# A change to a kernel

A Trainium2 kernel in raw Bass. Each change is traced through the code before it is run; then its result is given, and at the end why.

## The inputs

From the reference program:

~~~python
D_MODEL = 1024
BATCH = 1
SEQ = 512
DEPTH = 2
CTX_LEN = 256
GRID_W = 64
N_POOL_GROUPS = 4
POOL_GROUP = 128
POOL_WIDTH = N_POOL_GROUPS * POOL_GROUP
POOL_WINDOWS = (2, 4, 8, 16)
GLA_HEADS = 4
GLA_DK = 64
GLA_DV = 128
GLA_KW = GLA_HEADS * GLA_DK
GLA_VW = GLA_HEADS * GLA_DV
GATE_RANK = 16
GATE_TAU = 16.0
CHUNK = 64
D_FF = 2816
N_MOD = 9
EPS = 1e-6
OFF_K = 0
OFF_V = OFF_K + GLA_KW
OFF_AF = OFF_V + GLA_VW
OFF_AB = OFF_AF + GATE_RANK
OFF_Q = OFF_AB + GATE_RANK
OFF_R = OFF_Q + GLA_KW
OFF_POOL = OFF_R + GLA_VW
OFF_GP = OFF_POOL + POOL_WIDTH
OFF_GG = OFF_GP + D_MODEL
IN_COLS = OFF_GG + D_MODEL
kernel_name = "hybrid_pool_gla_macaron_dit"
_drawn_inputs = setup_inputs
def setup_inputs(seed: int = 0) -> dict:
    key = jax.random.key(seed)
    ks = jax.random.split(key, 24)
    f32 = jnp.float32
    L = DEPTH
    def nrm(k, shape, fan):
        return jax.random.normal(k, shape, f32) * (fan ** -0.5)
    def near_one(k, shape):
        return 1.0 + 0.02 * jax.random.normal(k, shape, f32)
    def small(k, shape, s):
        return s * jax.random.normal(k, shape, f32)
    return {
        "x": jax.random.normal(ks[0], (BATCH, SEQ, D_MODEL), f32),
        "c": jax.random.normal(ks[1], (BATCH, D_MODEL), f32),
        "ctx": jax.random.normal(ks[2], (BATCH, CTX_LEN, D_MODEL), f32),
        "c_ctx": jax.random.normal(ks[3], (D_MODEL,), f32),
        "w_mod": nrm(ks[4], (L, D_MODEL, N_MOD * D_MODEL), D_MODEL),
        "b_mod": small(ks[5], (L, N_MOD * D_MODEL), 0.02),
        "norm_w": near_one(ks[6], (L, 3, D_MODEL)),
        "ffn1_up": nrm(ks[7], (L, D_MODEL, 2 * D_FF), D_MODEL),
        "ffn1_down": nrm(ks[8], (L, D_FF, D_MODEL), D_FF),
        "w_in": nrm(ks[9], (L, D_MODEL, IN_COLS), D_MODEL),
        "w_af_up": nrm(ks[10], (L, GATE_RANK, GLA_KW), GATE_RANK),
        "b_af": small(ks[11], (L, GLA_KW), 0.1),
        "w_ab_up": nrm(ks[12], (L, GATE_RANK, GLA_KW), GATE_RANK),
        "b_ab": small(ks[13], (L, GLA_KW), 0.1),
        "gla_norm_w": near_one(ks[14], (L, GLA_DV)),
        "pool_w": nrm(ks[15], (L, N_POOL_GROUPS, POOL_GROUP, POOL_GROUP), POOL_GROUP),
        "pool_scale": near_one(ks[16], (L, POOL_WIDTH)),
        "w_br_pool": nrm(ks[17], (L, POOL_WIDTH, D_MODEL), POOL_WIDTH),
        "w_br_gla": nrm(ks[18], (L, GLA_VW, D_MODEL), GLA_VW),
        "w_out": nrm(ks[19], (L, D_MODEL, D_MODEL), D_MODEL),
        "ffn2_up": nrm(ks[20], (L, D_MODEL, 2 * D_FF), D_MODEL),
        "ffn2_down": nrm(ks[21], (L, D_FF, D_MODEL), D_FF),
        "final_norm_w": near_one(ks[22], (D_MODEL,)),
    }
def setup_inputs(seed=0):
    import zlib
    import numpy as np
    out = dict(_drawn_inputs(seed))
    spreads = {}
    factors = {'b_af': 3.124, 'b_ab': 3.597, 'gla_norm_w': 8.0, 'pool_scale': 6.014, 'final_norm_w': 2.82}
    for name, (base, spread) in spreads.items():
        noise = np.random.default_rng([zlib.crc32(name.encode()), seed]).standard_normal(out[name].shape)
        drawn = base * np.exp(spread * noise) if base else spread * noise
        out[name] = __import__('jax').numpy.asarray(drawn.astype(out[name].dtype))
    for name, factor in factors.items():
        out[name] = (out[name] * factor).astype(out[name].dtype)
    return out
~~~

## The kernel

This version passes the check below. Parts that the changes do not touch are left out, as marked.

~~~python
from contextlib import ExitStack
import numpy as np
import concourse.bass as bass
from concourse import mybir
P = 128
D = 1024
SEQ = 512
CTX = 256
NT = SEQ + CTX
DEPTH = 2
GRID_W = 64
GRID_H = SEQ // GRID_W
# ... lines 13 to 22 left out
N_MOD = 9
# ... lines 24 to 33 left out
DC = D // P
NCH = NT // CHUNK
NBLK = NT // P
XBLK = SEQ // P
MODC = N_MOD * DC
MODJ = MODC // 2
# ... lines 40 to 46 stand in the diff
F32R = mybir.dt.float32r
U8 = mybir.dt.uint8
ALU = mybir.AluOpType
ACT = mybir.ActivationFunctionType
ds = bass.ds
ROW_BMOD, ROW_NORM = 0, MODC
ROW_BAF = ROW_NORM + 3 * DC
ROW_BAB = ROW_BAF + 2
# ... lines 55 to 59 left out
BOTH = ((0, SEQ), (SEQ, CTX))
LATENT = ((0, SEQ),)
LATENT_HALVES = ((0, SEQ // 2), (SEQ // 2, SEQ // 2))
def make_plan():
    plan, unit, pair, job = [], 0, 0, START_JOBS
    def add(kind, layer, pairs, ffn=0, third=0, jobs=0, units=None, parts=BOTH, ahead=None):
        nonlocal unit, pair, job
        units = 2 * pairs if units is None else units
        plan.append(dict(kind=kind, layer=layer, ffn=ffn, third=third, unit=unit, pair=pair, parts=parts, ahead=ahead,
                         pairs=pairs, units=units, job=job if plan else job - 2, jobs=jobs))
        unit, pair, job = unit + units, pair + pairs, job + jobs
# ... lines 71 to 79 left out
    for layer in range(DEPTH):
        for ffn in range(2):
            first = layer == 0 and ffn == 0
# ... lines 83 to 87 left out
            jobs = []
# ... lines 89 to 108 left out
UNIT_JOBS = {3: ("z", 0), 4: ("z", 1), 5: ("z", 2), 6: ("z", 3), 7: ("vt", 0), 8: ("vt", 1)}
# ... lines 110 to 116 left out
def gla_slot(l, kind, pr=0, i=0):
# ... lines 118 to 130 left out
def parts_of(kind, layer, what=None):
# ... lines 132 to 136 left out
def build(nc, t):
    plan = make_plan()
    ctx = ExitStack()
    def sem(name):
        return ctx.enter_context(nc.semaphore(name))
    def sb(name, shape, dt=F32):
        return ctx.enter_context(nc.sbuf_tensor(name, shape, dt))
# ... lines 144 to 147 left out
    modv = sb("modv", [P, 2 * DEPTH * MODC])
    vecs = sb("vecs", [P, 2, P])
    ident = sb("ident", [P, P])
    ones = sb("ones", [P, P])
    masks = sb("masks", [P, 2, 2 * P], U8)
    gate = sb("gate", [P, 2 * DC])
# ... lines 154 to 159 stand in the diff
            self.stack, self.n = ExitStack(), 0
        def __call__(self, name, shape, dt=F32):
            return self.stack.enter_context(nc.sbuf_tensor(name, shape, dt))
        def skip(self, kib, name):
            return self(name, [P, kib * 256])
        def done(self):
            self.stack.close()
    lay = Layout()
# ... lines 168 to 175 left out
    lay.done()
    lay = Layout()
    first_mod = lay("first_mod", [P, START_JOBS - 2, DC, 2 * P])
# ... lines 179 to 185 stand in the diff
    ssq = lay("ssq", [P, NT])
    sq = lay("sq", [P, 2, NT])
    htmp = lay("htmp", [P, 2, NT])
    stmp = lay("stmp", [P, 2, NT])
# ... lines 190 to 195 stand in the diff
    whi_more = lay("whi_more", [P, 2, DC, P], F32R)
    wlo_more = lay("wlo_more", [P, 2, DC, P], F32R)
    lay.done()
    lay = Layout()
    lay.skip(48, "pad_proj")
# ... lines 201 to 214 left out
    lay = Layout()
# ... lines 216 to 225 left out
    lay = Layout()
# ... lines 227 to 231 left out
    lay = Layout()
# ... lines 233 to 235 left out
    lay = Layout()
# ... lines 237 to 240 left out
    def bank(b, c0=0, n=512):
        return ps[:, 512 * b + c0:512 * b + c0 + n]
# ... lines 243 to 248 left out
    lo_split = sem("lo_split")
    w_used = sem("w_used")
    pair_free = sem("pair_free")
# ... lines 252 to 258 stand in the diff
    set_up = sem("set_up")
    vec_t = sem("vec_t")
    vec_ready = sem("vec_ready")
    cond_ready = sem("cond_ready")
    xt_ready = sem("xt_ready")
    xt_used = sem("xt_used")
    mod_loaded = [sem(f"mod_loaded{i}") for i in range(2)]
# ... lines 266 to 273 stand in the diff
    ahead_done = sem("ahead_done")
    ahead_x = sem("ahead_x")
    var_ready = sem("var_ready")
    std_ready = sem("std_ready")
    rec_ready = sem("rec_ready")
    bc_ready = sem("bc_ready")
# ... lines 280 to 333 left out
    def segments(ph):
# ... lines 335 to 338 left out
        j0 = 1 if ph is plan[0] else 0
        j = j0 + ph["jobs"] // 2
        return [(a, b, w) for a, b, w in ((0, j0, False), (j0, j, True), (j, ph["pairs"] // 2, False)) if a < b]
    def at_least(eng, s, value):
        if not isinstance(value, int) or value > 0:
            eng.wait_ge(s, value)
    def first_mod_columns(j):
# ... lines 346 to 352 stand in the diff
            self.eng, self.s, self.n = eng, s, 0
        def link(self, ins):
            self.n += 1
            ins.then_inc(self.s, 1)
            self.eng.wait_ge(self.s, self.n)
# ... lines 358 to 371 left out
    def following(ph):
        nxt = plan[plan.index(ph) + 1]
        return nxt, {"proj": 1}.get(nxt["kind"], 2 * nxt["ffn"])
    def norm_parts(nxt):
        before = plan[plan.index(nxt) - 1] if nxt is not plan[0] else nxt
        return before["ahead"] or phase_parts(nxt)
# ... lines 378 to 383 stand in the diff
        hidden = sum(n for _, n in THIRDS)
        return hidden * (2 * l + ffn) + DC * (l + ffn) + sum(n for _, n in THIRDS[:third])
# ... lines 386 to 391 left out
    def follows_norm(ph):
        return ph["kind"] == "proj" or (ph["kind"] == "up" and ph["third"] == 0)
    def second_unit(ph):
        unit = ph["unit"] + 1
        return unit, unit % 4, unit % 2
    def is_split_ahead(ph, i, h, s):
# ... lines 398 to 405 stand in the diff
            pair = p0 + n
            pe.wait_ge(pair_free, pair - 1)
            if n == 0:
                first_pair(unit, pair % 2, BOTH, h_base(3 * l + 1), inside=inside)
                unit += 2
                continue
            for s, (what, _, _, _) in enumerate(units):
# ... lines 413 to 415 left out
                if unit - u0 in UNIT_JOBS:
                    job, g = UNIT_JOBS[unit - u0]
# ... lines 418 to 591 left out
    def proj_scalar(act, steps, l, u0, p0, split_hi):
        unit = 0
        for n, units in enumerate(proj_pairs()):
            buf = (p0 + n) % 2
            for s, (what, _, _, _) in enumerate(units):
# ... lines 597 to 607 left out
                job, g = UNIT_JOBS.get(unit, ("", 0))
                if job == "z":
                    row = (ROW_BAF, ROW_BAB)[g % 2] + g // 2
# ... lines 611 to 620 left out
    def gla_scalar(act, steps, l, u0, p0, split_hi):
        nb = blocks(l)
        c = nb * P
        fill, done = fill_units(), 0
# ... lines 625 to 720 left out
    def proj_vector(dve, steps, l, u0, p0, split_lo):
        nc.vector.memset(wup[:], 0.0).then_inc(set_up, 1)
        unit = 0
        for n, units in enumerate(proj_pairs()):
            buf = (p0 + n) % 2
            for s, (what, _, _, idx) in enumerate(units):
# ... lines 727 to 743 left out
                job, g = UNIT_JOBS.get(unit, ("", 0))
                if job == "z":
                    d = g % 2
                    row = (ROW_BAF, ROW_BAB)[d] + g // 2
# ... lines 748 to 776 left out
    def to_end(dve, l, pr):
# ... lines 778 to 780 left out
        for d in range(2):
            b = bsum[:, 2 * pr + d, :].rearrange("p (n c) -> p n c", c=CHUNK)
            e = (CHUNK - 1, 0)[d]
            nc.vector.tensor_tensor(kend(pr)[:, d, :].rearrange("p (n c) -> p n c", c=CHUNK),
                                    b[:, :, e:e + 1].to_broadcast([P, NCH, CHUNK]), b, ALU.subtract).then_inc(d_ready, 1)
    def scale_kend(dve, l, pr):
        for d in range(2):
            dve.wait_ge(eend_ready, 4 * l + 2 * pr + d + 1)
            nc.vector.tensor_tensor(kend(pr)[:, d, :], kq[:, pr, :], kend(pr)[:, d, :], ALU.mult).then_inc(kend_ready, 1)
    def scale_queries(dve, l, pr, d, h):
# ... lines 791 to 793 left out
        ins = nc.vector.tensor_tensor(qbd[r, d, h, 0:c], kq[r, 2 + pr, 0:c], qbd[r, d, h, 0:c], ALU.mult)
        if h:
            ins.then_inc(prep_ready, 1)
    def gla_vector(dve, steps, l, u0, split_lo):
        nb = blocks(l)
        done = 0
# ... lines 800 to 808 left out
        def mask_scores(pr, b):
# ... lines 810 to 813 left out
            nc.vector.copy_predicated(att[:, b % 2, :], masks[:, 1, :],
                                      bank(6 + b % 2, 2 * P, 2 * P)).then_inc(att_ready, 1)
        def state_step(pr, s):
# ... lines 817 to 820 left out
            for d, order in enumerate((FWD, BWD)):
                ch, nxt = order[s], order[s + 1]
                for h in range(2):
# ... lines 824 to 828 left out
                    else:
                        ins = nc.vector.scalar_tensor_tensor(
# ... lines 831 to 875 left out
    def gates_ahead_vector(dve, l, buf, split_branch):
        c = blocks(l) * P
        for g in range(4):
            dve.wait_ge(yp_hi, 4 * l + g + 1)
            nc.vector.scalar_tensor_tensor(
                out=yplo[:, g * NT:g * NT + c], in0=ps[:, 512 * pool_ps(g):512 * pool_ps(g) + c],
                scalar=vecs[:, l, ROW_PS + g:ROW_PS + g + 1], in1=yphi[:, g * NT:g * NT + c].bitcast(F32),
                op0=ALU.mult, op1=ALU.subtract).then_inc(misc_free, 1)
        split_branch()
        for h in range(HEADS):
            dve.wait_ge(obc_ready, 4 * l + (1, 3, 3, 4)[h])
            dve.wait_ge(oscaled, 4 * l + h + 1)
            nc.vector.scalar_tensor_tensor(
                out=kq[:, h // 2 + 2 * (h % 2), 0:c], in0=onorm_ps(h, buf)[:, 0:c], scalar=vecs[:, l, ROW_GN:ROW_GN + 1],
                in1=bsum[:, h, 0:c], op0=ALU.mult, op1=ALU.mult).then_inc(oy_ready, 1)
# ... lines 891 to 897 left out
    with ctx:
        block = ctx.enter_context(nc.Block())
        @block.sync
        def _(sp):
            wm = [t["w_mod"][l].rearrange("(c p) n -> p c n", p=P) for l in range(DEPTH)]
            def load_mod(job, layer, buf, unit):
                at_least(sp, w_used, unit)
                if isinstance(job, int) and job < START_JOBS + 2:
                    sp.wait_ge(mod_done, START_JOBS)
                else:
                    sp.wait_ge(mod_step, DC * 2 * (job - START_JOBS - 1))
                sp.dma_start(modraw[:, buf], wm[layer][:, :, ds((job - layer * MODJ) * 2 * P, 2 * P)]
                             ).then_inc(mod_loaded[buf], 16)
# ... lines 911 to 913 left out
            for l in range(DEPTH):
                for name, row in (("b_mod", ROW_BMOD), ("norm_w", ROW_NORM), ("b_af", ROW_BAF),
# ... lines 916 to 918 left out
                        src.rearrange("(r q) -> r q", q=P)
                    sp.dma_start(vrow[row:row + src.shape[0], l, :], src).then_inc(s_rows, 16)
# ... lines 921 to 927 stand in the diff
                f0, fk = THIRDS[ph["third"]]
                up = t["ffn1_up" if ph["ffn"] == 0 else "ffn2_up"][l].rearrange("(c p) n -> p c n", p=P)
                down = t["ffn1_down" if ph["ffn"] == 0 else "ffn2_down"][l].rearrange("(c p) n -> p c n", p=P)
# ... lines 931 to 934 left out
                if kind == "proj":
# ... lines 936 to 943 left out
                    sp.wait_ge(set_up, 2 + l)
# ... lines 945 to 983 left out
        def _(pe):
            def unit_products(unit, slot, kk, hi, lo, outs, chunk_wait, between=lambda slot: None):
                pe.wait_ge(hi_split, unit + 1)
                for k in range(kk):
                    if chunk_wait is not None:
# ... lines 989 to 1024 left out
            def norm_sum(parts, used, squares):
                blocks_in = [b for pt in parts for b in part_blocks(pt)]
                pe.wait_ge(sq_used, used)
                for j in range(SQ_ADDED - 1, DC):
                    if j >= SQ_ADDED:
                        pe.wait_ge(sq_ready, squares - DC + j + 1)
                    for b in blocks_in:
                        src = (ssq if j < SQ_ADDED else sq[:, j % 2])[:, b * P:(b + 1) * P]
                        mm = nc.tensor.matmul(bank(7, 256 + b, 1), src, ones[:, 0:1],
                                              start=(j < SQ_ADDED and b == blocks_in[0]),
                                              stop=(j == DC - 1 and b == blocks_in[-1]), skip_group_check=True)
                mm.then_inc(var_ready, 1)
            def norm_sum_ahead(ph, half):
                norm_sum((ph["ahead"][half],), ph["used"] + SQ_ADDED + 2 * half, ph["sq"] + DC + half * DC // 2)
            def norm_spread(n, parts, jobs):
                pe.wait_ge(mod_done, jobs)
                pe.wait_ge(rec_ready, n + 1)
                for pt in parts:
# ... lines 1043 to 1056 stand in the diff
            mm.then_inc(vec_t, 1)
            for q in s_x:
                pe.wait_ge(q, 16)
            for j in range(DC):
                at_least(pe, xt_used, j - 1)
                for b in range(NBLK):
# ... lines 1063 to 1093 stand in the diff
                    before = plan[n_ph - 1]
                    if n_ph and before["ahead"]:
                        if (n_pt, k) == (0, 2):
                            norm_sum_ahead(before, 1)
# ... lines 1098 to 1103 left out
            def products_ahead(ph, s, part, kk):
# ... lines 1105 to 1108 left out
                first = part is ph["ahead"][0]
# ... lines 1110 to 1123 left out
                mm.then_inc(ahead_done if first else w_used, 1)
# ... lines 1125 to 1133 left out
            for n_ph, ph in enumerate(plan):
                l, kind, u0, p0, j0 = ph["layer"], ph["kind"], ph["unit"], ph["pair"], ph["job"]
# ... lines 1136 to 1143 left out
                for a, b, jobs in segments(ph):
                    def body(i, jobs=jobs):
                        for h in range(2):
                            pair, buf = p0 + 2 * i + h, (p0 + h) % 2
# ... lines 1148 to 1155 left out
                            for s in range(2):
# ... lines 1157 to 1160 left out
                                first = h == 0 and s == 0
                                if kind == "up":
                                    mm = unit_products(unit, slot, DC, hhi, hlo, outs, None)
                                elif kind == "down":
                                    wait = (m_ready, m_before + 1) if first else None
                                    mm = unit_products(unit, slot, fk, mhi, mlo, outs, wait)
                                elif kind == "out":
                                    wait = (m_ready, m_base_merge(l) + 1) if first else None
# ... lines 1169 to 1173 left out
                                    mm = unit_products(unit, slot, DC, hhi, hlo, outs, None)
                                else:
                                    if s == 1:
# ... lines 1177 to 1184 stand in the diff
                if ph["ahead"]:
                    tail(ph, fk if kind == "down" else DC)
                if ph is plan[-1]:
                    norm_sum(LATENT, ph["used"] + SQ_ADDED, ph["sq"] + DC)
                    norm_spread(LAST_NORM, LATENT, DEPTH * MODJ)
            for j in range(DC):
                pe.wait_ge(ht_ready, h_base(3 * DEPTH) + j + 1)
# ... lines 1192 to 1196 left out
        def _(act):
            steps = Steps(act, act_step)
# ... lines 1199 to 1202 left out
            def split_hi_ahead(ph, s):
# ... lines 1204 to 1208 left out
                else:
                    act.wait_ge(w_used, ph["unit"])
                    act.wait_ge(mod_done, jobs_before(ph))
# ... lines 1212 to 1250 left out
            def root(n, parts):
                act.wait_ge(var_ready, n + 1)
                b, nb = parts[0][0] // P, sum(pt[1] for pt in parts) // P
                nc.scalar.activation(tok[:, b:b + nb], bank(7, 256 + b, nb), ACT.Sqrt, bias=eps[:, 0:1],
                                     scale=1.0 / D).then_inc(std_ready, 1)
            def hi_chunk(i, a, l, which, parts, tmp):
# ... lines 1257 to 1259 left out
                sh = cond_of(parts[c]) * DEPTH * MODC + l * MODC + 3 * which * DC + j
                nc.scalar.activation(hhi[:, j * NT + t0:j * NT + t0 + m], tmp(i)[:, t0:t0 + m],
                                     ACT.Identity, bias=modv[:, sh:sh + 1]).then_inc(hhi_ready, 1)
            def norm_chunk(ph, i):
# ... lines 1264 to 1273 stand in the diff
                                           ACT.Silu)
            ins.then_inc(cond_ready, 1)
            for j in range(DC):
                act.wait_ge(xt_ready, j + 1)
# ... lines 1278 to 1287 stand in the diff
                l, kind, u0, p0 = ph["layer"], ph["kind"], ph["unit"], ph["pair"]
                parts = phase_parts(ph)
                c = sum(pt[1] for pt in parts)
# ... lines 1291 to 1294 left out
                for a, b, jobs in segments(ph):
                    def body(i, jobs=jobs):
                        for h in range(2):
                            pair, buf = p0 + 2 * i + h, (p0 + h) % 2
# ... lines 1299 to 1346 left out
        def _(dve):
            steps = Steps(dve, dve_step)
            def split_lo(unit, slot4, slot2):
                dve.wait_ge(hi_split, unit + 1)
                nc.vector.tensor_tensor(wlo[:, slot2], wraw[:, slot4], whi[:, slot2].bitcast(F32),
                                        ALU.subtract).then_inc(lo_split, 1)
# ... lines 1353 to 1359 stand in the diff
                            ins = nc.vector.tensor_scalar(macc[:, buf, c, :], modraw[:, buf, 0, :],
                                                          cond[:, c * DC:c * DC + 1], None, ALU.mult)
                        else:
                            dve.wait_ge(mod_step, 2 * DC * (job - START_JOBS) + 2 * k - 1 + c)
                            ins = nc.vector.scalar_tensor_tensor(
                                out=macc[:, buf, c, :], in0=modraw[:, buf, k, :],
# ... lines 1366 to 1398 stand in the diff
                for e in range(2):
                    sc = e * DEPTH * MODC + l * MODC + (3 * which + 1) * DC
                    steps.link(nc.vector.scalar_tensor_tensor(
                        out=amul[:, e * DC:(e + 1) * DC], in0=modv[:, sc:sc + DC], scalar=1.0,
                        in1=vecs[:, l, ROW_NORM + which * DC:ROW_NORM + (which + 1) * DC],
                        op0=ALU.add, op1=ALU.mult))
            def scaled(i, a, parts, tmp, factor):
# ... lines 1406 to 1410 left out
                nc.vector.scalar_tensor_tensor(
                    out=tmp(i)[:, t0:t0 + m], in0=x[:, j * NT + t0:j * NT + t0 + m],
                    scalar=amul[:, c:c + 1], in1=factor[:, t0:t0 + m],
                    op0=ALU.mult, op1=ALU.mult).then_inc(ht_ready, 1)
            def rest(i, a, l, which, parts, tmp):
# ... lines 1416 to 1419 left out
                nc.vector.scalar_tensor_tensor(
                    out=hlo[:, j * NT + t0:j * NT + t0 + m], in0=tmp(i)[:, t0:t0 + m],
                    scalar=modv[:, sh:sh + 1], in1=hhi[:, j * NT + t0:j * NT + t0 + m].bitcast(F32),
                    op0=ALU.add, op1=ALU.subtract).then_inc(h_ready, 1)
# ... lines 1424 to 1440 left out
            def update_ahead(ph, s, half):
# ... lines 1442 to 1448 left out
                nc.vector.scalar_tensor_tensor(
                    out=x[:, n * NT + t0:n * NT + t0 + m], in0=bank(3 * (p % 2) + s % 2, 0, m),
                    scalar=gate[:, e * DC + n:e * DC + n + 1], in1=x[:, n * NT + t0:n * NT + t0 + m],
                    op0=ALU.mult, op1=ALU.add).then_inc(pair_free if half and s % 2 else ahead_x, 1)
            def tail(ph):
# ... lines 1454 to 1465 left out
                dve.wait_ge(bc_ready, ph["norm"] + 1)
# ... lines 1467 to 1478 left out
                dve.wait_ge(bc_ready, ph["norm"] + 2)
                for i in range(DC, 2 * DC):
                    norm_chunk(ph, i)
# ... lines 1482 to 1493 stand in the diff
            split_lo(*second_unit(plan[0]))
            dve.wait_ge(bc_ready, 1)
            for i in range(2 * DC + 1):
                norm_step(i, 0, 0, 0, BOTH, two_rows, ps[:, 3072:3072 + NT])
            for n_ph, ph in enumerate(plan):
                l, kind, u0, p0, j0 = ph["layer"], ph["kind"], ph["unit"], ph["pair"], ph["job"]
                parts = phase_parts(ph)
                c = sum(pt[1] for pt in parts)
                if kind == "proj":
# ... lines 1503 to 1515 stand in the diff
                    def body(i, jobs=jobs):
                        for h in range(2):
                            pair, buf = p0 + 2 * i + h, (p0 + h) % 2
                            unit, job = u0 + 4 * i + 2 * h, j0 + 2 * i + h
                            if kind == "gates" and h == 0 and isinstance(i, int) and i == 0:
                                gates_ahead_vector(dve, l, buf, lambda: split_lo(unit + 2, (u0 + 2) % 4, u0 % 2))
                            if not is_split_ahead(ph, i, h, 1):
                                split_lo(unit + 1, (u0 + 2 * h + 1) % 4, (u0 + 1) % 2)
                            if jobs:
                                mod_accumulate(job, (j0 + h) % 2, range(DC // 2))
# ... lines 1526 to 1533 stand in the diff
                                for pt in parts:
                                    ins = nc.vector.tensor_tensor(mtmp[:, h, pt[0]:pt[0] + pt[1]], pair_ps(buf, 1, pt),
                                                                  stmp[:, h, pt[0]:pt[0] + pt[1]], ALU.mult)
# ... lines 1537 to 1541 left out
                            elif kind in ("down", "out"):
                                dve.wait_ge(w_used, unit + 2)
                                for s in range(2):
                                    n = 4 * i + 2 * h + s
                                    for t0, m in parts:
                                        e = cond_of((t0, m))
                                        ins = nc.vector.scalar_tensor_tensor(
# ... lines 1549 to 1554 left out
                            else:
                                dve.wait_ge(w_used, unit + 2)
                                dve.wait_ge(pair_free, pair)
                                for s in range(2):
                                    for t0, m in parts:
                                        v = mf[:, s, ds(i * NT + t0, m)]
                                        ins = nc.vector.tensor_tensor(v, pair_ps(buf, s, (t0, m)), v, ALU.mult)
                                ins.then_inc(pair_free, 1)
                                dve.wait_ge(pair_free, pair + 1)
                                nc.vector.tensor_tensor(mf[:, 1, ds(i * NT, c)], mf[:, 0, ds(i * NT, c)],
                                                        mf[:, 1, ds(i * NT, c)], ALU.add).then_inc(merge_ready, 1)
                                dve.wait_ge(mhi_done, m_base_merge(l) + i + 1)
# ... lines 1567 to 1574 stand in the diff
            reciprocals(LAST_NORM, LATENT)
            dve.wait_ge(bc_ready, LAST_NORM + 1)
            for j in range(DC):
                at_least(dve, out_t, j - 1)
                nc.vector.scalar_tensor_tensor(out=htmp[:, j % 2, 0:SEQ], in0=x[:, j * NT:j * NT + SEQ],
                                               scalar=vecs[:, 1, ROW_X1 + j:ROW_X1 + j + 1], in1=ps[:, 3072:3072 + SEQ],
                                               op0=ALU.mult, op1=ALU.mult).then_inc(ht_ready, 1)
        @block.gpsimd
        def _(pool):
            steps = Steps(pool, pool_step)
            def add_squares(j, parts, squares, used):
# ... lines 1586 to 1588 left out
                nc.gpsimd.tensor_tensor(ssq[:, t0:t0 + c], ssq[:, t0:t0 + c], sq[:, j % 2, t0:t0 + c],
                                        ALU.add).then_inc(sq_used, 1)
# ... lines 1591 to 1604 left out
            def pool_groups(l, p0):
                pool.wait_ge(s_mix, 16 * 4 * (l + 1))
                pool.wait_ge(misc_ready, MISC * l + 8)
                for g, w in enumerate(WINDOWS):
# ... lines 1609 to 1630 left out
                    sums, free = windows(GRID_W, w, rows)
# ... lines 1632 to 1636 left out
                    ins = nc.gpsimd.tensor_tensor(tokens, free, tokens, ALU.subtract)
                    if l < DEPTH - 1:
# ... lines 1639 to 1641 left out
                        sums, free = windows(CTX, w, 1)
# ... lines 1643 to 1648 left out
                        ins = nc.gpsimd.tensor_tensor(src[:, None, SEQ:NT], free, src[:, None, SEQ:NT], ALU.subtract)
# ... lines 1650 to 1657 left out
            for ph in plan:
                l, kind, u0, p0 = ph["layer"], ph["kind"], ph["unit"], ph["pair"]
                if kind == "proj":
# ... lines 1661 to 1672 left out
                    for h in range(HEADS):
# ... lines 1674 to 1678 left out
                        nc.gpsimd.tensor_tensor(bsum[:, h, 0:c], kq[:, h // 2 + 2 * (h % 2), 0:c], bsum[:, h, 0:c],
                                                ALU.mult).then_inc(oscaled, 1)
# ... lines 1681 to 1722 left out
~~~

## The check

Each version is built for the chip and then run in the instruction-level simulator with its race detector on. The run must end, and the outputs must be finite and agree with the reference within bounds. A version can fail by a data race, a semaphore race, a deadlock, NaN or inf, wrong values, a read of memory that it has not written, or a refusal by the build. The simulator fills memory that was never written with NaN and refuses most reads of bytes that still belong to an earlier tile.

## Change 1, to the kernel above

~~~diff
--- before.py
+++ after.py
@@ -40,7 +40,11 @@
 START_JOBS = 2 * DC // 2
 THIRDS = ((0, 8), (8, 8), (16, 6))
 SQ_ADDED = DC - 2
-FIRST_BANKS = (4, 0, 1, 2)
+FIRST_BANKS = (4, 0)
+VEC_JOBS = 4
+BLK = 32
+JOB_COLS = 2 * 2 * P // BLK
+FIRST_ORDER = (0, 1, 4, 5, 2, 3, 6, 7)
 POOL_REC = GRID_H + GRID_W
 POOL_PAD = GRID_H * (GRID_W + 8)
 F32 = mybir.dt.float32
@@ -154,6 +158,7 @@
     amul = sb("amul", [P, 2 * DC])
     cond = sb("cond", [P, 2 * DC])
     eps = sb("eps", [P, 1])
+    fold = sb("fold", [P, BLK])
     tok = sb("tok", [P, HEADS * NBLK])
     class Layout:
         def __init__(self):
@@ -179,7 +184,11 @@
     xrow = lay("xrow", [P, NBLK, D])
     vrow = lay("vrow", [P, 2, P])
     mrow = lay("mrow", [P, 4 * P])
-    mod_row = lay("mod_row", [P, 2 * P * START_JOBS])
+    mod_row = lay("mod_row", [P, 2 * P * (START_JOBS - VEC_JOBS)])
+    lay.done()
+    lay = Layout()
+    lay.skip(111, "pad_first")
+    first_acc = lay("first_acc", [P, VEC_JOBS, 2, 2 * P])
     lay.done()
     lay = Layout()
     lay.skip(96, "pad_ffn")
@@ -190,6 +199,7 @@
     mtmp = lay("mtmp", [P, 2, NT])
     modraw = lay("modraw", [P, 2, DC, 2 * P])
     macc = lay("macc", [P, 2, 2, 2 * P])
+    mred = lay("mred", [P, 2, 8, JOB_COLS])
     lay.done()
     lay = Layout()
     lay.skip(123, "pad_more")
@@ -252,7 +262,8 @@
     silu_done = sem("silu_done")
     mhi_done = sem("mhi_done")
     m_ready = sem("m_ready")
-    s_const = sem("s_const")
+    s_ident = sem("s_ident")
+    s_mask = sem("s_mask")
     s_x = [sem(f"x_landed{i}") for i in range(2)]
     s_rows = sem("s_rows")
     s_mix = sem("s_mix")
@@ -266,8 +277,12 @@
     first_loaded = [sem(f"first_loaded{i}") for i in range(START_JOBS)]
     first_row = sem("first_row")
     first_t = sem("first_t")
+    first_step = sem("first_step")
+    first_sum = sem("first_sum")
     mod_step = sem("mod_step")
     mod_sum = sem("mod_sum")
+    mod_turned = sem("mod_turned")
+    mod_reduced = sem("mod_reduced")
     mod_done = sem("mod_done")
     sq_ready = sem("sq_ready")
     sq_used = sem("sq_used")
@@ -346,7 +361,7 @@
         n = START_JOBS - 2
         return first_mod[:, j] if j < n else modraw[:, j - n]
     def first_mod_ps(j):
-        b = FIRST_BANKS[j // 2]
+        b = FIRST_BANKS[(j - VEC_JOBS) // 2]
         return ps[0:2, 512 * b + 2 * P * (j % 2):512 * b + 2 * P * (j % 2 + 1)]
     class Steps:
         def __init__(self, eng, s):
@@ -378,6 +393,9 @@
     def tail_slots(ph, s):
         unit = ph["unit"] + DC // 2 + s
         return (whi, wlo, unit % 2) if s < 2 else (whi_more, wlo_more, s - 2)
+    def jobs_of(ph):
+        n0 = ph["job"] + (2 if ph is plan[0] else 0)
+        return n0, n0 + ph["jobs"]
     def jobs_before(ph):
         return min(ph["job"] + ph["jobs"], DEPTH * MODJ)
     def m_base(l, ffn, third=0):
@@ -398,8 +416,14 @@
         return (follows_norm(ph) or ph["kind"] == "gates") and isinstance(i, int) and i == h == 0 and s == 1
     def is_branch_ahead(ph, i, h, s):
         return ph["kind"] == "gates" and isinstance(i, int) and i == h == 0 and s == 2
+    def jobs_pending(ph):
+        before = plan[plan.index(ph) - 1] if ph is not plan[0] else ph
+        return before if before["jobs"] and ph is not plan[0] else None
+    def batches_before(ph):
+        return sum(1 for p in plan[:plan.index(ph)] if p["jobs"])
     def peeled(ph, a):
-        return (a == 0 and (follows_norm(ph) or ph["kind"] == "gates")) or (a == 1 and ph is plan[0])
+        return (a == 0 and (follows_norm(ph) or ph["kind"] == "gates" or jobs_pending(ph) is not None)) \
+            or (a == 1 and ph is plan[0])
     def proj_tensor(pe, l, u0, p0, unit_products, first_pair, inside):
         unit = u0
         for n, units in enumerate(proj_pairs()):
@@ -921,7 +945,7 @@
             sp.dma_start(vrow[ROW_X1:ROW_X1 + DC, 0, :], t["c"][0].rearrange("(r q) -> r q", q=P)).then_inc(s_rows, 16)
             sp.dma_start(vrow[ROW_X2:ROW_X2 + DC, 0, :], t["c_ctx"].rearrange("(r q) -> r q", q=P)).then_inc(s_rows, 16)
             sp.dma_start(vrow[ROW_X1:ROW_X1 + DC, 1, :], t["final_norm_w"].rearrange("(r q) -> r q", q=P)).then_inc(s_rows, 16)
-            for j in range(START_JOBS):
+            for j in FIRST_ORDER:
                 sp.dma_start(first_mod_columns(j), wm[0][:, :, j * 2 * P:(j + 1) * 2 * P]).then_inc(first_loaded[j], 16)
             for ph in plan:
                 l, kind, u0, j0 = ph["layer"], ph["kind"], ph["unit"], ph["job"]
@@ -1043,14 +1067,15 @@
                     for b in part_blocks(pt):
                         mm = nc.tensor.transpose(bank(6, b * P, P), tok[:, b:b + 1].to_broadcast([P, P]), ident[:])
                 mm.then_inc(bc_ready, 1)
-            def mod_sums(job, buf):
-                pe.wait_ge(mod_step, DC * 2 * (job + 1 - START_JOBS))
-                for c in range(2):
-                    for h in range(2):
-                        mm = nc.tensor.matmul(bank(6, 2 * c + h, 1), macc[:, buf, c, h * P:(h + 1) * P],
-                                              ones[:, 0:1], start=True, stop=True)
+            def mod_sums(ph):
+                n0, n1 = jobs_of(ph)
+                pe.wait_ge(mod_reduced, n1 - START_JOBS)
+                at = plan.index(ph) % 2, n0 - ph["job"], n1 - ph["job"]
+                for q in range(P // BLK):
+                    mm = nc.tensor.matmul(bank(6, 0, 4 * (n1 - n0))[BLK * q:BLK * (q + 1)], fold[:],
+                                          mred[:, at[0], at[1]:at[2], q:JOB_COLS:P // BLK], start=True, stop=True)
                 mm.then_inc(mod_sum, 1)
-            pe.wait_ge(s_const, 32)
+            pe.wait_ge(s_ident, 16)
             pe.wait_ge(s_rows, 16 * 15)
             for l in range(DEPTH):
                 mm = nc.tensor.transpose(bank(7, l * P, ROWS[l]), vrow[0:ROWS[l], l, :], ident[0:ROWS[l], 0:ROWS[l]])
@@ -1063,31 +1088,42 @@
                     mm = nc.tensor.transpose(bank(2 * (j % 2), b * P, P), xrow[:, b, j * P:(j + 1) * P], ident[:])
                 mm.then_inc(xt_ready, 1)
             pe.wait_ge(set_up, 1)
+            both = cond[:].rearrange("p (c k) -> p k c", c=2)
+            def first_products(j):
+                pe.wait_ge(cond_ready, 1)
+                pe.wait_ge(first_loaded[j], 16)
+                if j >= VEC_JOBS + 2:
+                    pe.wait_ge(xt_used, DC)
+                for k in range(DC):
+                    mm = nc.tensor.matmul(first_mod_ps(j), both[:, k, :], first_mod_columns(j)[:, k, :],
+                                          start=(k == 0), stop=(k == DC - 1))
+                mm.then_inc(mod_sum, START_JOBS // VEC_JOBS)
             def transpose_first_mod(i):
                 pe.wait_ge(first_row, i + 1)
                 for b in range(4 * i, 4 * i + 4):
                     mm = nc.tensor.transpose(bank(5, 2 * b, 2), mod_row[0:2, b * P:(b + 1) * P], ident[0:2, 0:2])
                 mm.then_inc(first_t, 1)
-            pe.wait_ge(cond_ready, 1)
-            both = cond[:].rearrange("p (c k) -> p k c", c=2)
-            for j in range(START_JOBS):
-                if j == START_JOBS // 2:
-                    pe.wait_ge(set_up, 1)
-                    norm_sum(BOTH, SQ_ADDED, DC)
-                    pe.wait_ge(rec_ready, 1)
-                    for b in range(NBLK):
-                        mm = nc.tensor.transpose(bank(6, b * P, P), tok[:, b:b + 1].to_broadcast([P, P]), ident[:])
-                    mm.then_inc(bc_ready, 1)
-                pe.wait_ge(first_loaded[j], 16)
-                if j == 2:
-                    pe.wait_ge(xt_used, DC)
-                for k in range(DC):
-                    mm = nc.tensor.matmul(first_mod_ps(j), both[:, k, :], first_mod_columns(j)[:, k, :],
-                                          start=(k == 0), stop=(k == DC - 1))
-                mm.then_inc(mod_sum, 1)
-                if j % 2 == 0 and j:
-                    transpose_first_mod(j // 2 - 1)
-            transpose_first_mod(START_JOBS // 2 - 1)
+            def first_sums(i):
+                pe.wait_ge(first_step, 2 * DC * (i + 1))
+                for j in (2 * i, 2 * i + 1):
+                    for c in range(2):
+                        for h in range(2):
+                            mm = nc.tensor.matmul(bank(5, P + 4 * j + 2 * c + h, 1), first_acc[:, j, c, h * P:(h + 1) * P],
+                                                  ones[:, 0:1], start=True, stop=True)
+                mm.then_inc(first_sum, 1)
+            first_products(VEC_JOBS)
+            first_products(VEC_JOBS + 1)
+            norm_sum(BOTH, SQ_ADDED, DC)
+            first_sums(0)
+            pe.wait_ge(rec_ready, 1)
+            for b in range(NBLK):
+                mm = nc.tensor.transpose(bank(6, b * P, P), tok[:, b:b + 1].to_broadcast([P, P]), ident[:])
+            mm.then_inc(bc_ready, 1)
+            first_products(VEC_JOBS + 2)
+            transpose_first_mod(0)
+            first_products(VEC_JOBS + 3)
+            first_sums(1)
+            transpose_first_mod(1)
             pe.wait_ge(xt_used, DC)
             def second_half(n_ph):
                 def inside(n_pt, k):
@@ -1177,8 +1213,8 @@
                                         pe.wait_ge(yg_ready, 4 * (l + 1))
                                     mm = unit_products(unit, slot, 4, (yphi, yghi)[s], (yplo, yglo)[s], outs, None)
                                 mm.then_inc(w_used, 1)
-                            if jobs:
-                                mod_sums(j0 + 2 * i + h, (j0 + h) % 2)
+                                if first and isinstance(i, int) and i == 0 and jobs_pending(ph):
+                                    mod_sums(jobs_pending(ph))
                             if gates_first:
                                 pe.wait_ge(oy_ready, 4 * l + 3)
                     repeat(pe, a, b, peeled(ph, a), body)
@@ -1264,10 +1300,10 @@
                 nxt, which = following(ph)
                 hi_chunk(i, 3 * nxt["layer"] + which, nxt["layer"], which, norm_parts(nxt),
                          lambda j: htmp[:, j % 2])
-            act.dma_start(ident[:], t["const_ident"]).then_inc(s_const, 16)
+            act.dma_start(ident[:], t["const_ident"]).then_inc(s_ident, 16)
             act.dma_start(xrow[:, 0:XBLK, :], t["x"][0].rearrange("(b p) n -> p b n", p=P)).then_inc(s_x[0], 16)
             act.dma_start(xrow[:, XBLK:NBLK, :], t["ctx"][0].rearrange("(b p) n -> p b n", p=P)).then_inc(s_x[1], 16)
-            act.dma_start(mrow[:], t["const_mask"]).then_inc(s_const, 16)
+            act.dma_start(mrow[:], t["const_mask"]).then_inc(s_mask, 16)
             act.wait_ge(vec_ready, 1)
             for c in range(2):
                 ins = nc.scalar.activation(cond[:, c * DC:(c + 1) * DC], vecs[:, 0, ROW_X1 + c * DC:ROW_X1 + (c + 1) * DC],
@@ -1278,10 +1314,10 @@
                 nc.scalar.activation(x[:, j * NT:(j + 1) * NT], bank(2 * (j % 2), 0, NT), ACT.Copy).then_inc(xt_used, 1)
                 act.wait_ge(xt_used, j + 1)
                 squares(0, j, BOTH)
+            act.wait_ge(set_up, 1)
+            root(0, BOTH)
             split_hi(0, 0, 0)
-            act.wait_ge(set_up, 1)
             split_hi(*second_unit(plan[0]))
-            root(0, BOTH)
             for i in range(DC * len(BOTH)):
                 hi_chunk(i, 0, 0, 0, BOTH, lambda j: htmp[:, j % 2])
             for n_ph, ph in enumerate(plan):
@@ -1353,7 +1389,6 @@
             def mod_accumulate(job, buf, ks):
                 if ks[0] == 0:
                     dve.wait_ge(mod_loaded[buf], 8 * job + (16 - 8 * buf - 8 * START_JOBS))
-                    at_least(dve, mod_sum, job - 1)
                 for k in ks:
                     for c in range(2):
                         if k == 0:
@@ -1366,33 +1401,70 @@
                                 scalar=cond[:, c * DC + k:c * DC + k + 1], in1=macc[:, buf, c, :],
                                 op0=ALU.mult, op1=ALU.add)
                         ins.then_inc(mod_step, 1)
-            def mod_finish(job, layer):
-                dve.wait_ge(mod_sum, job + 1)
+            def mod_reduce(ph, job, buf, i, h):
+                dve.wait_ge(mod_step, DC * 2 * (job + 1 - START_JOBS))
+                nc.vector.transpose(htmp[:, 0, 0:4 * P], macc[:, buf].rearrange("p c n -> p (c n)")).then_inc(mod_turned, 1)
+                dve.wait_ge(mod_turned, job + 1 - START_JOBS)
+                at = JOB_COLS * (8 * (plan.index(ph) % 2) + h)
+                nc.vector.tensor_reduce(mred[:].rearrange("p a j n -> p (a j n)")[:, ds(2 * JOB_COLS * i + at, JOB_COLS)],
+                                        htmp[:, 0, 0:4 * P].rearrange("p (j n) -> p j n", n=BLK),
+                                        mybir.AxisListType.X, ALU.add).then_inc(mod_reduced, 1)
+            def mod_finish(ph):
+                n0, n1 = jobs_of(ph)
+                layer = (n0 >= MODJ) * 1
+                dve.wait_ge(mod_sum, START_JOBS + batches_before(ph) + 1)
+                sums = bank(6, 0, 4 * (n1 - n0)).rearrange("p (j c h) -> p j c h", c=2, h=2)
+                row = ROW_BMOD + 2 * (n0 - layer * MODJ)
                 for c in range(2):
+                    at = c * DEPTH * MODC + 2 * n0
                     ins = nc.vector.tensor_tensor(
-                        modv[:, ds(c * DEPTH * MODC + 2 * job, 2)], bank(6, 2 * c, 2),
-                        vecs[:, layer, ds(ROW_BMOD + 2 * (job - layer * MODJ), 2)], ALU.add)
-                ins.then_inc(mod_done, 1)
+                        modv[:, at:at + 2 * (n1 - n0)].rearrange("p (j h) -> p j h", h=2), sums[:, :, c, :],
+                        vecs[:, layer, row:row + 2 * (n1 - n0)].rearrange("p (j h) -> p j h", h=2), ALU.add)
+                ins.then_inc(mod_done, n1 - n0)
             def reciprocals(n, parts):
                 dve.wait_ge(std_ready, n + 1)
                 b, nb = parts[0][0] // P, sum(pt[1] for pt in parts) // P
                 nc.vector.reciprocal(tok[:, b:b + nb], tok[:, b:b + nb]).then_inc(rec_ready, 1)
+            def first_accumulate(i):
+                for j in (2 * i, 2 * i + 1):
+                    dve.wait_ge(first_loaded[j], 16)
+                columns = first_mod[:, 2 * i:2 * i + 2]
+                for k in range(DC):
+                    if i == 1 and k == DC // 2:
+                        reciprocals(0, BOTH)
+                    for c in range(2):
+                        acc = first_acc[:, 2 * i:2 * i + 2, c, :]
+                        scalar = cond[:, c * DC + k:c * DC + k + 1]
+                        if k == 0:
+                            ins = nc.vector.tensor_scalar(acc, columns[:, :, 0, :], scalar, None, ALU.mult)
+                        else:
+                            dve.wait_ge(first_step, 2 * DC * i + 2 * k - 1 + c)
+                            ins = nc.vector.scalar_tensor_tensor(out=acc, in0=columns[:, :, k, :], scalar=scalar, in1=acc,
+                                                                 op0=ALU.mult, op1=ALU.add)
+                        ins.then_inc(first_step, 1)
             def first_modulation():
-                for i in range(START_JOBS // 2):
-                    if i == 2:
-                        reciprocals(0, BOTH)
-                    dve.wait_ge(mod_sum, 2 * i + 2)
+                first_accumulate(0)
+                first_accumulate(1)
+                for i in range(2):
+                    dve.wait_ge(mod_sum, 4 * i + 4)
                     nc.vector.tensor_copy(mod_row[0:2, 4 * i * P:4 * (i + 1) * P],
                                           ps[0:2, 512 * FIRST_BANKS[i]:512 * (FIRST_BANKS[i] + 1)]
                                           ).then_inc(first_row, 1)
-                split_lo(0, 0, 0)
-                dve.wait_ge(first_t, START_JOBS // 2)
-                n = 2 * START_JOBS
+                    if i == 0:
+                        split_lo(0, 0, 0)
+                dve.wait_ge(first_t, 2)
+                dve.wait_ge(first_sum, 2)
+                n = 2 * VEC_JOBS
                 for e in range(2):
+                    at = e * DEPTH * MODC
+                    nc.vector.tensor_tensor(
+                        modv[:, at:at + n].rearrange("p (j h) -> p j h", h=2),
+                        bank(5, P, 2 * n).rearrange("p (j c h) -> p j c h", c=2, h=2)[:, :, e, :],
+                        vecs[:, 0, ROW_BMOD:ROW_BMOD + n].rearrange("p (j h) -> p j h", h=2), ALU.add)
                     ins = nc.vector.tensor_tensor(
-                        modv[:, e * DEPTH * MODC:e * DEPTH * MODC + n],
+                        modv[:, at + n:at + 2 * START_JOBS],
                         bank(5, 0, 2 * n).rearrange("p (n c) -> p n c", c=2)[:, :, e],
-                        vecs[:, 0, ROW_BMOD:ROW_BMOD + n], ALU.add)
+                        vecs[:, 0, ROW_BMOD + n:ROW_BMOD + 2 * START_JOBS], ALU.add)
                 ins.then_inc(mod_done, START_JOBS)
             def amplitudes(l, which):
                 dve.wait_ge(mod_done, mod_needed(l, 3 * which + 2))
@@ -1482,12 +1554,16 @@
                 norm_chunk(ph, 2 * DC)
             dve.memset(ones[:], 1.0)
             dve.memset(eps[:], EPS).then_inc(set_up, 1)
+            dve.wait_ge(s_ident, 16)
+            steps.link(nc.vector.tensor_tensor(fold[:], ident[:, 0:BLK], ident[:, BLK:2 * BLK], ALU.add))
+            for q in (2, 3):
+                steps.link(nc.vector.tensor_tensor(fold[:], fold[:], ident[:, BLK * q:BLK * (q + 1)], ALU.add))
             dve.wait_ge(vec_t, 1)
             for l in range(DEPTH):
                 ins = nc.vector.tensor_copy(vecs[:, l, 0:ROWS[l]], bank(7, l * P, ROWS[l]))
             ins.then_inc(vec_ready, 1)
             dve.wait_ge(cond_ready, 1)
-            dve.wait_ge(s_const, 32)
+            dve.wait_ge(s_mask, 16)
             nc.vector.tensor_copy(masks[:].rearrange("p d n -> p (d n)"), mrow[:])
             first_modulation()
             amplitudes(0, 0)
@@ -1503,13 +1579,16 @@
                     proj_vector(dve, steps, l, u0, p0, split_lo)
                     gla_vector(dve, steps, l, u0, split_lo)
                     continue
-                if (kind == "down" and ph["third"] == 0) or kind == "out":
+                def make_gates(kind=kind, l=l, ph=ph):
                     w = {"out": 5}.get(kind, 2 + 6 * ph["ffn"])
                     dve.wait_ge(mod_done, mod_needed(l, w + 1))
                     for e in range(2):
                         g0 = e * DEPTH * MODC + l * MODC + w * DC
                         steps.link(nc.vector.tensor_scalar(gate[:, e * DC:(e + 1) * DC], modv[:, g0:g0 + DC],
                                                            1.0 if kind == "out" else 0.5, None, ALU.mult))
+                needs_gates = (kind == "down" and ph["third"] == 0) or kind == "out"
+                if needs_gates and not jobs_pending(ph):
+                    make_gates()
                 m0 = m_base(l, ph["ffn"], ph["third"])
                 s0 = m0 - DC * (l + ph["ffn"])
                 for a, b, jobs in segments(ph):
@@ -1526,8 +1605,13 @@
                             if not (isinstance(i, int) and ph is plan[-1] and 2 * i + h == ph["pairs"] - 1) \
                                     and not is_branch_ahead(ph, i, h, 2):
                                 split_lo(unit + 2, (u0 + 2 * h + 2) % 4, u0 % 2)
+                            if h == 0 and isinstance(i, int) and i == 0 and jobs_pending(ph):
+                                mod_finish(jobs_pending(ph))
+                                if needs_gates:
+                                    make_gates()
                             if jobs:
                                 mod_accumulate(job, (j0 + h) % 2, range(DC // 2, DC))
+                                mod_reduce(ph, job, (j0 + h) % 2, i, h)
                             if kind == "up":
                                 dve.wait_ge(silu_done, s0 + 2 * i + h + 1)
                                 at_least(dve, m_ready, m0 + 2 * i + h - 1)
@@ -1567,8 +1651,6 @@
                                 nc.vector.tensor_tensor(mlo[:, ds(i * NT, c)], mf[:, 1, ds(i * NT, c)],
                                                         mhi[:, ds(i * NT, c)].bitcast(F32),
                                                         ALU.subtract).then_inc(m_ready, 1)
-                            if jobs:
-                                mod_finish(job, (j0 >= MODJ) * 1)
                     repeat(dve, a, b, peeled(ph, a), body)
                 if ph["ahead"]:
                     tail(ph)
~~~

### Trace

1. Hunks in order.
 - Constants: `FIRST_BANKS` is cut to two banks; `VEC_JOBS=4`, `BLK=32`, `JOB_COLS=16` and `FIRST_ORDER` are added.
 - SBUF: `fold` [P,32], a half-size `mod_row`, `first_acc` at 111 KiB, and `mred` after `macc`.
 - Semaphores: `s_const` becomes `s_ident`/`s_mask`; `first_step`, `first_sum`, `mod_turned` and `mod_reduced` are new.
 - Helpers: `first_mod_ps`, `jobs_of`, `jobs_pending`, `batches_before` and `peeled`.
 - Sync: load order. Tensor: batched `mod_sums`, start-up order, and the call moved into the next phase.
 - Scalar: `root` moves ahead of the splits. Vector: `mod_reduce`, batched `mod_finish`, `first_accumulate`, `fold`, `make_gates`.

2. Space. The ffn layout runs 96 ssq, 99 sq, 105 htmp, 111 stmp, 117 mtmp, 123 modraw, 139 macc, 143 mred, ending at 144 KiB. `mred` is 2·8·16·4 = 1024 B. If the left-out fixed buffers are x (24576) and wraw/whi/wlo (32768), they and the printed ones total about 61.5 KB, so 147456 + 61476 = 208932 against about 212,800 usable. The ffn layout fits by about 4 KB, with those sizes inferred. `first_acc` (8 KiB, 111 to 119) lies over `stmp` and the start of `mtmp`, and stays clear of `modraw`, where columns 6 and 7 land. `stmp` should take its first data after PE's first unit products, which PE issues after `first_sums(1)`.

3. Start-up progress. PE runs products 4 and 5, norm_sum, first_sums(0), the wait on `rec_ready`, product 6, transpose 0, product 7, first_sums(1), transpose 1. Could it form a cycle with DVE and ACT? DVE runs accumulate(0) to `first_step` 16, which releases first_sums(0). It then runs accumulate(1), and at k=4 `reciprocals` needs `std_ready`. ACT's `root` needs only `var_ready`, incremented by norm_sum, which sits before first_sums(0). `rec_ready` follows. The copy of row 0 needs `mod_sum` 4 (two products at +2 each), and row 1 needs 8. `split_lo(0,0,0)` waits for ACT's split, which follows `root`. Every wait has an earlier producer.

4. First accumulation. The wait is `2 * DC * i + 2 * k - 1 + c`. For i=0, k=1, c=0 it is 1, the (0,0) step; k=7, c=1 gives 14, the (6,1) step. For i=1, k=1, c=0 it is 17. Each read-after-write on DVE is therefore ordered by a semaphore; the Trainium skill's VectorE page says that the DRAIN after each op does not make one safe. Shapes are [P,2,256] on both sides, with a [P,1] scalar.

5. Start-up banks. Jobs 4 and 5 use bank 4, jobs 6 and 7 bank 0. Bank 0 also held x transposes, and `if j >= VEC_JOBS + 2` waits `xt_used` for DC, so ACT has read them. Bank 5 takes transposes in columns 0 to 15 and sums in 128 to 143. Each is a complete single matmul, so a cleared written bit costs nothing. DVE reads after `first_t` 2 and `first_sum` 2, when PE's writes there are over. Destinations: modv 0..7 from jobs 0 to 3, 8..15 from jobs 4 to 7. The count `START_JOBS` matches.

6. Is the new reduction the right sum? The DVE transpose works in 32×32 blocks: htmp[32a+r, 32b+s] = macc[32a+s, 32b+r]. Reducing over s gives mred[32a+r, b]. `fold[p,c]` is 1 where p%32 = c, so the matmul adds over a. Block b = 8c+4h+q, and `q:JOB_COLS:4` selects the four (c,h) pairs, written to partitions 32q..32q+31. Column 128h+32q+r of the job thus lands at partition 32q+r, column (j,c,h), which is what `mod_finish` unpacks. Output starts 0/32/64/96 are legal column tiles. The out is 2-D [32,4J] and the moving operand 3-D [P,J,4] with equal element counts; whether the builder objects is not visible.

7. Counts for jobs. plan[0] has job 6, so `jobs_of` starts at 8. Its bodies start at i=1, giving job 8 and mred index 2, while mod_sums uses at[1] = 8-6 = 2. For the first job, `mod_turned` waits 1 and mod_step 16. PE waits `mod_reduced` for n1-8, one per job. `mod_sum` reaches 8 at start-up, and the first batch waits 8+0+1 = 9, the second 10. `mod_done` adds n1-n0, preserving the totals.

8. Reuse. `mred` alternates by phase parity; the phase p+2 write follows `mod_finish` in p+1, which waited for PE's read. `macc` has lost its `mod_sum` wait, but PE no longer reads it; its readers are DVE itself. `htmp[:, 0]` is scratch: in plan[0] DVE finishes the norm first, and `rest` consumes ACT's `hhi`, so ACT's reads of htmp precede. The next transpose over htmp is ordered after the previous reduce by `mod_reduce`'s wait on `mod_step`, whose last increments come from DVE steps issued after that reduce. Tails use htmp after the bodies.

9. Deferred sums. In the next phase at i=0, h=0, PE does unit s=0, increments `w_used`, then runs mod_sums. DVE runs split_lo(unit+1), split_lo(unit+2), then mod_finish. split_lo(unit+2) needs ACT's split, which can rely on the already-given `w_used`. PE's wait is on the prior phase's last reduce, already issued on DVE. No circular wait. `make_gates` runs after mod_finish and before the gate is used, and `peeled` makes i an integer there.

10. Could a batch be left without a consumer, as when its successor is "proj", whose vector branch does `continue`? Could an ahead phase with its own jobs wait on `mod_done` for `jobs_before(ph)`? The job assignment is in left-out lines. Capacities 6+4+8+4+6 give 28, taking 8 to 36 = MODJ without the last down, so an assignment that avoids this exists. With such a plan, norm_spread's `mod_done` wait orders DVE's bank 6 read before PE's rewrite.

11. Constants. DVE waits `s_ident` before `fold` and `s_mask` before the mask copy; PE waits `s_ident`. The fold steps are linked, so PE sees `fold` through `mod_reduced`.

12. Weighing. No printed line yields a fault. The remaining hazards are the unseen job plan (a deadlock) and the builder's view of the new operands. The riskiest new access is mod_sums' read of `mred` and write of bank 6 one phase late; `pe.wait_ge(mod_reduced, n1 - START_JOBS)` and the `mod_sum` wait in mod_finish close it. The forecast is a pass.

Verdict before the run: it passes the check (chance of passing: 76 in 100).

### Result

The version passed the check. It also gave the right result on a Trainium2 chip.

## Why change 1 passed

A near version deadlocked:

~~~text
DeadlockException: Deadlock detected!
simulate(): machine quiescent with 49 timeline(s) still parked — deadlock:
  core 0 I-14382: parked on SemWait { wait: SyncWait { sync_type: semaphore, id: 141, ant_name: Some("mod_done"), wait_mode: sem_ge_imm, wait_value: Some(36), wait_reg: None }, receive_overhead_ns: 8 }
  core 0 I-18093: parked on SemWait { wait: SyncWait { sync_type: semaphore, id: 104, ant_name: Some("hi_split"), wait_mode: sem_ge_imm, wait_value: Some(67), wait_reg: None }, receive_overhead_ns: 7 }
[cut]
~~~

From that version to this one:

~~~diff
--- before.py
+++ after.py
@@ -394,6 +394,7 @@
         unit = ph["unit"] + DC // 2 + s
         return (whi, wlo, unit % 2) if s < 2 else (whi_more, wlo_more, s - 2)
-    def first_job(ph):
-        return ph["job"] + (2 if ph is plan[0] else 0)
+    def jobs_of(ph):
+        n0 = ph["job"] + (2 if ph is plan[0] else 0)
+        return n0, n0 + ph["jobs"]
     def jobs_before(ph):
         return min(ph["job"] + ph["jobs"], DEPTH * MODJ)
@@ -1068,5 +1069,5 @@
                 mm.then_inc(bc_ready, 1)
             def mod_sums(ph):
-                n0, n1 = first_job(ph), jobs_before(ph)
+                n0, n1 = jobs_of(ph)
                 pe.wait_ge(mod_reduced, n1 - START_JOBS)
                 at = plan.index(ph) % 2, n0 - ph["job"], n1 - ph["job"]
@@ -1410,5 +1411,5 @@
                                         mybir.AxisListType.X, ALU.add).then_inc(mod_reduced, 1)
             def mod_finish(ph):
-                n0, n1 = first_job(ph), jobs_before(ph)
+                n0, n1 = jobs_of(ph)
                 layer = (n0 >= MODJ) * 1
                 dve.wait_ge(mod_sum, START_JOBS + batches_before(ph) + 1)
~~~

The easiest place to break is the batch's job range in plan[0]. There `job` is 6, because `add` stores `job - 2` for the first phase, while its bodies with jobs start at i=1 and so accumulate jobs 8 to 7+jobs. `jobs_of` applies the shift of two to both ends: `n0 = ph["job"] + (2 if ph is plan[0] else 0)` and `return n0, n0 + ph["jobs"]`. Then `ins.then_inc(mod_done, n1 - n0)` counts every reduced job.

The near version shifted only the start: `n0, n1 = first_job(ph), jobs_before(ph)`, with `jobs_before` returning 6+jobs uncapped. Its first batch therefore stops two jobs early. `mod_done` gains jobs-2 instead of jobs, two jobs' sums are never made, and every later total is two short. The message shows I-14382 parked on `mod_done` for 36; layer 0 has `MODC // 2` = 36 jobs, so the count likely stands at 34. The `hi_split` wait for 67 on I-18093 is likely a consequence; the message names no pair.

The rule comes from the code: the increments of `mod_done` must equal the jobs that the waits count. The passing version keeps it, and it also gave the right result on a chip.

The trace in hindsight. The deciding step is 7: it sets plan[0]'s start at 8, has PE wait for `n1-8`, one per job, and finds that `mod_done` adds n1-n0 per batch, "preserving the totals". That is the count the near version broke. Step 12 names the late `mod_sums` as riskiest rather than this count, though the line it quotes contains n1.

No step's conclusion proves false, though step 7's "Its bodies start at i=1" holds only for the bodies with jobs: `segments` also gives plan[0] a body at i=0 without jobs. Step 10 rested on left-out lines and a guessed capacity split; step 2 rested on inferred buffer sizes, and its timing of `stmp` was a guess. The pass settles that the job plan leaves no waiter stuck, that the space fits, and that the builder accepts the operands of `mod_sums` left open in step 6.

To carry over. When per-item semaphore increments are batched into one increment of a computed range, check both ends of that range against the items actually produced, especially in a first phase whose base index is shifted.
